# A change to a kernel

A Trainium2 kernel in raw Bass. Each change is traced through the code before it is run; then its result is given, and at the end why.

## The inputs

From the reference program:

~~~python
D_MODEL = 1024
BATCH = 1
SEQ = 256
DEPTH = 2
N_MEM = 256
D_MIX = D_MODEL
CONV_HEADS = 4
CONV_DIM = D_MIX // 4
CONV_WIDTH = 3
REC_HEADS = 4
REC_DIM = D_MIX // 2
REC_HEAD_DIM = REC_DIM // REC_HEADS
REC_EXPAND = 128
REC_FDIM = REC_HEADS * REC_EXPAND
CHUNK = 64
POOL_DIM = D_MIX - CONV_DIM - REC_DIM
POOL_WINDOWS = (2, 4, 8, 16)
POOL_GROUP = POOL_DIM // len(POOL_WINDOWS)
D_IN = 3 * CONV_DIM + 2 * REC_FDIM + 2 * REC_DIM + POOL_DIM
CA_HEADS = 4
CA_HEAD_DIM = D_MODEL // CA_HEADS
D_FF = 2816
ALPHA = (2.0 * DEPTH) ** 0.25
BETA = (8.0 * DEPTH) ** -0.25
LN_EPS = 1e-5
RMS_EPS = 1e-6
DEPTH_2 = 1
PLE_DIM = 256
LRU_WIDTH = D_MODEL
LRU_BLOCKS = 8
LRU_BLOCK = LRU_WIDTH // LRU_BLOCKS
CONV_WIDTH_2 = 4
LRU_C = 8.0
LRU_A_MIN = 0.9
LRU_A_MAX = 0.999
GLA_HEADS = 4
GLA_DK = D_MODEL // 2 // GLA_HEADS
GLA_DV = D_MODEL // GLA_HEADS
GLA_RANK = 16
GLA_TAU = 16.0
GLA_CHUNK = 64
N_EXPERTS = 32
TOP_K = 4
D_FF_2 = D_MODEL
SWIGLU_LIMIT = 7.0
SWIGLU_ALPHA = 1.702
def setup_inputs(seed=0):
    out = dict(first_inputs(seed))
    for name, value in second_inputs(seed + 1).items():
        if name != "x":
            out[name + "_2"] = value
    return out
def setup_inputs(seed=0):
    import zlib
    import numpy as np
    out = dict(_drawn_inputs(seed))
    spreads = {}
    factors = {'rec_norm_g': 4.74,
     'pool_scale': 3.691,
     'ln2_g_2': 8.66,
     'ln2_b_2': 8.146,
     'w_ple_gate_2': 23.656,
     'b_ple_gate_2': 200.0,
     'p_2': 5.97,
     'w_ple_2': 5.932}
    for name, (base, spread) in spreads.items():
        noise = np.random.default_rng([zlib.crc32(name.encode()), seed]).standard_normal(out[name].shape)
        drawn = base * np.exp(spread * noise) if base else spread * noise
        out[name] = __import__('jax').numpy.asarray(drawn.astype(out[name].dtype))
    for name, factor in factors.items():
        out[name] = (out[name] * factor).astype(out[name].dtype)
    return out
~~~

## The kernel

This version passes the check below. Parts that the changes do not touch are left out, as marked.

~~~python
from contextlib import ExitStack, contextmanager
import numpy as np
import concourse.bass as bass
from concourse import mybir
F32 = mybir.dt.float32
F32R = mybir.dt.float32r
U8 = mybir.dt.uint8
ALU = mybir.AluOpType
ACT = mybir.ActivationFunctionType
AX = mybir.AxisListType
P = 128
T = 256
TT = T // P
D = 1024
DT = D // P
LAYERS = 2
FF = 2816
CH = 256
NCH = FF // CH
RING = 12
# ... lines 21 to 26 left out
EXPERTS = 32
TOPK = 4
LIMIT = 7.0
CAP = 64
# ... lines 31 to 43 left out
WH, XH, XL, ML = 6, 9, 10, 11
LNP = {0: KT, 1: PR, 2: KT, 3: IG, "A": IG, "B": IG}
BDOWN, BUPROWS, ROUTER, BEFORE = 5120, TH + 1024, 20000, 20256
EXTRA = (1024, Y, XC, IG, V, R)
# ... lines 48 to 54 stand in the diff
    def __init__(self):
        self.place, self.per = {}, {}
        self.old_place, self.old_per = None, None
        self.slots = {}
# ... lines 59 to 63 left out
    def __init__(self, book, sem, key, unit=1):
        self.book, self.sem, self.key, self.unit = book, sem, key, unit
        self.n, self.loops = 0, []
    def add(self, name):
        self.n += 1
        assert (self.key, name) not in self.book.place, (self.key, name)
        self.book.place[self.key, name] = (self.n, tuple(self.loops))
        return self.sem
    def at(self, name, plus=0, **iters):
        if self.book.old_place is None:
            return 1
        n, loops = self.book.old_place[self.key, name]
        v = plus + n
        for loop in loops:
            per = self.book.old_per[self.key, loop]
            it = iters[loop] if loop in iters else self.book.iters[loop]
            if per and not (isinstance(it, int) and it == 0):
                v = v + it * per
        return v * self.unit
# ... lines 83 to 97 left out
class Fork:
# ... lines 99 to 102 left out
    def end(self, branch, offset):
        for i, ln in enumerate(self.lines):
            self.book.place[ln.key, (self.name, branch)] = (ln.n, ())
            if self.book.old_place is not None:
                ends = [self.book.old_place[ln.key, (self.name, b)][0] for b in ("few", "many")]
                if max(ends) > ln.n:
                    if ln.n > self.start[i]:
                        self.eng.wait_ge(ln.sem, ln.n + offset[i])
                    self.eng.sem_inc(ln.sem, max(ends) - ln.n)
            self.most[i] = max(self.most[i], ln.n)
            ln.n = self.start[i]
    def level(self, branch, ln):
        mark = (self.name, "level")
        self.book.place[ln.key, mark + (branch,)] = (ln.n, ())
        if self.book.old_place is not None:
            most = max(self.book.old_place[ln.key, mark + (b,)][0] for b in ("few", "many"))
            if most > ln.n:
                self.eng.wait_ge(ln.sem, ln.n)
                self.eng.sem_inc(ln.sem, most - ln.n)
# ... lines 122 to 144 left out
def program(nc, book, a):
    book.iters = {}
    with ExitStack() as ctx:
# ... lines 148 to 154 left out
        work_halves, at = {}, 0
# ... lines 156 to 163 left out
        hT = sb("hT", [P, DT, T])
        ident = sb("ident", [P, P])
# ... lines 166 to 183 left out
        ps = ctx.enter_context(nc.psum_tensor("ps", [P, 8, 512], F32))
        loaded = [line(f"loaded{s}", 16) for s in range(RING + len(EXTRA))]
        used = [line(f"used{s}") for s in range(RING + len(EXTRA))]
        emptied = [line(f"emptied{b}") for b in range(8)]
        pe_full = line("pe_full")
        act_done = line("act_done")
        dve_done = line("dve_done")
# ... lines 191 to 206 left out
        def w(off, size, shape=None, **kw):
            v = work[:, off:off + size]
            return v.rearrange(shape, **kw) if shape else v
# ... lines 210 to 220 left out
        xh = ring_halves[XH][:].rearrange("p (k t) -> p k t", k=DT)
        xl = ring_halves[XL][:].rearrange("p (k t) -> p k t", k=DT)
        mh = work_halves[MEMH][:].rearrange("p (k t) -> p k t", k=DT)
        ml = ring_halves[ML][:].rearrange("p (k t) -> p k t", k=DT)
# ... lines 225 to 254 left out
        def before_ln(tag):
            n, L = tag if len(tag) == 2 else (tag[0], 0)
            return {0: ("x",) if L == 0 else (3, L - 1), 1: (0, L), 2: (1, L), 3: (2, L), "A": (3, LAYERS - 1),
                    "B": ("A",)}[n]
        def cell(s):
            return ring[:, s, :] if s < RING else w(EXTRA[s - RING], SLOT)
# ... lines 261 to 266 stand in the diff
        def plain(eng):
            eng.sem_inc(passed, 1)
        block = ctx.enter_context(nc.Block())
        @block.sync
        def _(sp):
            xin = a["x"].rearrange("a (t p) n -> p (a t) n", p=P)
            sp.dma_start(ident[:], a["c_ident"]).then_inc(x_in[0].add("ident"), 16)
# ... lines 274 to 290 left out
            def load_pair(name, second, src):
# ... lines 292 to 305 left out
                elif s == RING + 2:
                    sp.wait_ge(h_ready.sem, h_ready.at(("h", ("A",))))
                    sp.wait_ge(dve_done.sem, dve_done.at("rows"))
                else:
                    sp.wait_ge(pe_full.sem, pe_full.at(("ple", 1, 1)))
                    sp.wait_ge(dve_done.sem, dve_done.at(("y", "g", 3)))
                lo, step = EXTRA[s - RING], EXTRA[s2 - RING] - EXTRA[s - RING]
                dst = w(lo, 2 * step, "p (s n) -> p s n", s=2)[:, :, 0:SLOT]
                sp.dma_start(dst, src.rearrange("p (s n) -> p s n", s=2)).then_inc(loaded[s].sem, 16)
            def columns(wt, c0):
                return wt.rearrange("(k p) n -> p k n", p=P)[:, :, c0:c0 + CH]
# ... lines 317 to 324 left out
            def params():
# ... lines 326 to 338 left out
                for nm, at in COLS_EVEN_ODD.items():
                    sp.dma_start(work[at:at + 4, Y + 384:Y + 640], a[nm].rearrange("a (k n) -> (a k) n", n=CH))\
# ... lines 341 to 351 left out
            def ffn(tag, wg, wu, wd):
# ... lines 353 to 356 left out
                def gate(c):
                    load((tag, "gate", c), g[:, L, :, c * CH:c * CH + CH], "p (k n) -> p k n", k=DT)
                def up(c):
                    load((tag, "up", c), u[:, L, :, c * CH:c * CH + CH], "p (k n) -> p k n", k=DT)
# ... lines 361 to 364 left out
                if tag[0] == "f2":
                    sp.wait_ge(pe_full.sem, pe_full.at(("sc", 3, L)))
# ... lines 367 to 383 left out
            for L in range(LAYERS):
# ... lines 385 to 388 left out
                def win_cols(name, c0):
                    load((name, L), win[:, L, :, c0:c0 + CH], "p (k n) -> p k n", k=DT)
                def full_cols(name, nm, c0):
                    load((name, L), wl(nm)[:, L, :, c0:c0 + CH], "p (k n) -> p k n", k=DT)
# ... lines 393 to 399 left out
                for j in range(4):
                    full_cols(f"ck{j}", "ca_k", CH * j)
# ... lines 402 to 407 left out
                sp.wait_ge(pe_full.sem, pe_full.at(("ms", "r", 1, L)))
                ln_params((1, L), lng, lnb, L * 4 + 1)
                for j in range(4):
                    full_cols(f"cq{j}", "ca_q", CH * j)
# ... lines 412 to 415 left out
            def cols2(name, c0):
                load(name, columns(win2, c0), "p (k n) -> p k n", k=DT)
            for j in range(4):
                cols2(f"xa{j}", CH * j)
            load("glr", win2.rearrange("(k p) n -> p k n", p=P)[:, :, 5120:5136], "p (k n) -> p k n", k=DT)
            for j in range(2):
                cols2(f"q{j}", 2048 + CH * j)
            cols2("k0", 2560)
            load("lrur", a["lru_w_r_2"].rearrange("a g c d -> c (a g) d"), "p (g d) -> p g d", g=8)
            cols2("k1", 2560 + CH)
# ... lines 426 to 434 left out
            for j in range(4):
                cols2(f"go{j}", 4096 + CH * j)
            for j in range(4):
                cols2(f"mb{j}", 6160 + CH * j)
            for j in range(4):
                cols2(f"ga{j}", 1024 + CH * j)
            sp.wait_ge(dve_done.sem, dve_done.at("scan"))
            ln_params(("A",), a["ln1_g_2"], a["ln1_b_2"])
# ... lines 443 to 448 left out
            for j in range(4):
                cols2(f"ma{j}", 5136 + CH * j)
# ... lines 451 to 455 left out
            sp.wait_ge(pe_full.sem, pe_full.at(("O", "g", 3)))
# ... lines 457 to 461 left out
            def expert(i, e):
                for k in range(0, DT, 2):
                    load_pair(weight(i, "u", k), weight(i, "u", k + 1), wup[:, e, k // 2, :])
                for j in range(0, 4, 2):
                    load_pair(weight(i, "d", j), weight(i, "d", j + 1), wdn[:, e, j // 2, :])
            pos[0] = 0
# ... lines 468 to 478 stand in the diff
            for j in range(4):
                load(f"pg{j}", rows(wpg, 2 * j), "p (k n) -> p k n", k=2)
            s = pos[0] % RING
# ... lines 482 to 495 left out
        def _(pe):
            for s in range(RING + len(EXTRA)):
                pe.sem_inc(used[s].sem, 1)
            for b in range(8):
                pe.sem_inc(emptied[b].sem, 1)
            def open_bank(b, name):
                emptied[b].add(name)
                pe.wait_ge(emptied[b].sem, emptied[b].at(name))
            def evacuated(b, name):
                pe.wait_ge(emptied[b].sem, emptied[b].at(name, 1))
# ... lines 506 to 511 left out
            def full(mm, name):
                mm.then_inc(pe_full.add(name), 1)
            def by_columns(name, bank, xhigh=xh, xlow=xl):
# ... lines 515 to 517 left out
                for pt in range(2):
                    for k in range(DT):
                        o = k * CH + pt * P
                        for n, (wt, x) in enumerate(((high, xhigh), (high, xlow), (low, xhigh))):
                            mm = pe.matmul(ps[:, bank, pt * T:pt * T + T], wt[:, o:o + P], x[:, k, :],
                                           start=(k == 0 and n == 0), stop=(k == DT - 1 and n == 2))
# ... lines 524 to 533 left out
            def by_rows(name, lhs, start=False, stop=False, opening=None, t0_event=None):
                pe.wait_ge(lo_done.sem, lo_done.at(name))
                for t in range(TT):
# ... lines 537 to 541 left out
                    if t == 0 and t0_event:
                        full(mm, t0_event)
# ... lines 544 to 546 left out
            def strip(tag, k):
                return bass.ds(CH * (k // 2) + k % 2, P, step=2) if tag[0] == "A" else slice(k * P, k * P + P)
            def transposes(tag, t, src):
# ... lines 550 to 552 left out
                for k in range(DT):
# ... lines 554 to 557 left out
                    mm = pe.transpose(ps[:, b + k // 4, (k % 4) * P:(k % 4) * P + P], src[:, t, strip(tag, k)],
                                      ident[:])
                full(mm, ("T", tag, t))
            def normed(tag, t):
                pe.wait_ge(dve_done.sem, dve_done.at(("hn", tag, t)))
            def turned_copied(tag, t):
                for b in range(2):
                    evacuated(t_bank(tag, t) + b, ("T", tag, t))
            def tail(tag, parts):
# ... lines 567 to 571 left out
                full(mm, ("t0", tag))
# ... lines 573 to 578 left out
            def first_pair(tag, pair):
                (a_name, a_bank), (b_name, b_bank) = pair
                def half(name, bank, t, pts):
                    for pt in pts:
                        for k in range(DT):
                            o = k * CH + pt * P
                            mm = pe.matmul(ps[:, bank, pt * T + t * P:pt * T + t * P + P],
                                           ring[:, slot_of[name], o:o + P], hT[:, k, t * P:t * P + P],
                                           start=(k == 0), stop=(k == DT - 1))
# ... lines 588 to 600 left out
            def whole_columns(name, bank):
                open_bank(bank, name)
                s = arrived(name)
                for pt in range(2):
                    for k in range(DT):
                        mm = pe.matmul(ps[:, bank, pt * T:pt * T + T],
                                       ring[:, s, k * CH + pt * P:k * CH + pt * P + P], hT[:, k, :],
                                       start=(k == 0), stop=(k == DT - 1))
# ... lines 609 to 611 left out
            def ffn(tag, before, after):
# ... lines 613 to 629 left out
                def turn_memory(t):
# ... lines 631 to 634 left out
                    for k in range(DT):
                        mm = pe.transpose(ps[:, b + k // 4, (k % 4) * P:(k % 4) * P + P],
                                          ring[:, s, t * D + k * P:t * D + k * P + P], ident[:])
                    if t == 0:
                        full(mm, ("T", "mem", 0))
                    else:
                        release(mm, "mem")
                for c in range(1, 9):
# ... lines 643 to 645 left out
                    if opening and c == 5:
                        pe.wait_ge(prm.sem, prm.at("all"))
                        open_bank(0, "params")
                        for b, n in enumerate((128, 102, 16)):
                            pe.transpose(ps[:, 0, b * P:b * P + n], work[0:n, Y + b * P:Y + b * P + P],
                                         ident[0:n, 0:n])
                        for r in range(2):
                            mm = pe.transpose(ps[:, 0, 272 + 8 * r:280 + 8 * r],
                                              work[0:8, bass.ds(Y + 384 + r, P, step=2)], ident[0:8, 0:8])
                        full(mm, "params")
# ... lines 656 to 662 left out
            def level(tag, lv):
# ... lines 664 to 668 left out
                if lv == 8:
                    open_bank(6, ("A", tag, lv, 0))
# ... lines 671 to 673 left out
                    full(mm, ("A", tag, lv, 0))
                    return
                for t in range(TT):
                    b = (6 if lv % 2 == 0 else 2) + t
                    open_bank(b, ("A", tag, lv, t))
# ... lines 679 to 761 left out
            def cross_attention(L):
# ... lines 763 to 772 left out
                def turn(hd, bank):
# ... lines 774 to 776 left out
                    for t in range(TT):
                        for mt in range(2):
                            mm = pe.transpose(ps[:, bank, mt * T + t * P:mt * T + t * P + P],
                                              prob[:, t, mt * P:mt * P + P], ident[:])
                    full(mm, ("pT", hd, L))
                def weighted(hd, turned_bank, bank):
                    evacuated(turned_bank, ("pT", hd, L))
# ... lines 784 to 790 left out
                    full(mm, ("co", hd, L))
                def mixed_ready(hd, bank):
                    evacuated(bank, ("co", hd, L))
# ... lines 794 to 830 left out
            for k in range(DT):
                mm = pe.matmul(ps[0:16, 0, 0:T], ring[:, s, k * 16:k * 16 + 16], hT[:, k, :],
                               start=(k == 0), stop=(k == DT - 1))
# ... lines 834 to 837 left out
            def lru(which, js, banks):
                s = arrived("lru" + which)
                for j, b in zip(js, banks):
# ... lines 841 to 845 left out
                    if j < 3:
                        full(mm, ("lru", which, j))
# ... lines 848 to 854 left out
            evacuated(0, "glr")
            s = arrived("glg")
            for j in range(2):
# ... lines 858 to 862 left out
                if j == 0:
                    full(mm, ("zg", 0))
# ... lines 865 to 872 left out
            evacuated(1, "q0")
            evacuated(2, "q1")
            evacuated(3, "k0")
            evacuated(2, "k1")
# ... lines 877 to 882 left out
            for b in range(4, 8):
                evacuated(b, "v")
            outputs(g, 8, w(V, 2048, "p (t n) -> p t n", t=TT))
            by_columns("ga3", 1)
            for j in range(2):
# ... lines 888 to 894 left out
                full(mm, ("ms", "g", j))
# ... lines 896 to 916 left out
            after = ("A",)
# ... lines 918 to 921 left out
            full(mm, ("t0", after))
# ... lines 923 to 928 left out
            def router(t):
# ... lines 930 to 932 left out
                for k in range(DT):
                    mm = pe.matmul(ps[:, 2 * t, 0:32], hT[:, k, t * P:t * P + P], w(ROUTER + k * 32, 32),
                                   start=False, stop=(k == DT - 1))
                full(mm, ("router", t))
            def embedding(t, half):
# ... lines 938 to 942 left out
                full(mm, ("ple", t, half))
# ... lines 944 to 946 left out
            for t in range(TT):
                for kt in range(2):
                    mm = pe.transpose(ps[:, 1, kt * T + t * P:kt * T + t * P + P],
                                      w(PTOK + t * 256 + kt * P, P), ident[:])
            full(mm, "ptok")
            pe.wait_ge(tables.sem, tables.at("all"))
            router(0)
            evacuated(1, "ptok")
# ... lines 955 to 959 left out
            for r in range(4):
                mm = pe.transpose(ps[:, 3, r * P:r * P + P], work[:, bass.ds(BUPROWS + r, P, step=4)], ident[:])
            full(mm, "bup")
# ... lines 963 to 971 left out
            full(mm, "pos")
            embedding(1, 1)
            open_bank(1, "gT")
            pe.wait_ge(dve_done.sem, dve_done.at("gates"))
# ... lines 976 to 990 stand in the diff
            def whole_rows(name, lhs, is_first, is_last, here=False):
                s = slot_of[name] if here else arrived(name)
                for kk in range(2):
                    for t in range(TT):
                        for half in range(2):
                            mm = pe.matmul(ps[:, 4 + 2 * t + half, :], lhs(kk, t),
# ... lines 997 to 1009 stand in the diff
                        lo = half * CAP
                        mm = pe.matmul(ps[:, 4 + 2 * t + half, :], work[lo:lo + CAP, GGT + t * P:GGT + t * P + P],
                                       work[lo:lo + CAP, YS:YS + 512], start=False, stop=False,
                                       skip_group_check=True)
                    if name == "end few":
                        full(mm, (name, t))
                if name != "end few":
                    full(mm, name)
            def few():
# ... lines 1019 to 1026 stand in the diff
                        for x in range(2):
                            for lo, c0 in ((0, 0), (CAP, D)):
                                mm = pe.matmul(ps[lo:lo + CAP, x, :],
                                               work[:, XG + k * CAP:XG + k * CAP + CAP],
                                               cell(s)[:, c0 + 512 * x:c0 + 512 * x + 512],
                                               start=(k == 0), stop=(k == DT - 1))
# ... lines 1033 to 1038 stand in the diff
                    for f in range(4):
                        mm = pe.transpose(ps[:, x, f * P:f * P + P],
                                          gut[:, bass.ds(512 * x + f, P, step=4)], ident[:])
# ... lines 1042 to 1048 stand in the diff
                    full(mm, (ph, "GT"))
                def down(ph):
                    open_bank(3, (ph, "y"))
                    for j in range(4):
# ... lines 1053 to 1056 left out
                        for kk in range(2):
                            f = 2 * j + kk
                            for half in range(2):
                                mm = pe.matmul(ps[half * CAP:half * CAP + CAP, 3, :],
                                               work[:, ACTS + f * CAP:ACTS + f * CAP + CAP],
                                               cell(s)[:, kk * D + half * 512:kk * D + half * 512 + 512],
                                               start=(f == 0), stop=(f == DT - 1))
                        mm.then_inc(used[s].sem, 1)
# ... lines 1065 to 1083 stand in the diff
                def gate_up(ph, j):
                    for what, bank, c0 in (("g", 2 * (j % 2), 0), ("u", 2 * (j % 2) + 1, D)):
                        open_bank(bank, (ph, "all", what, j))
                        for pt in range(2):
                            o = c0 + 512 * (j // 2) + 2 * (j % 2) + pt
                            for k in range(DT):
# ... lines 1090 to 1092 left out
                                mm = pe.matmul(ps[:, bank, pt * T:pt * T + T], cell(s)[:, bass.ds(o, P, step=4)],
                                               hT[:, k, :], start=(k == 0), stop=(k == DT - 1))
                                if (j, what, pt) == (3, "u", 1):
                                    mm.then_inc(used[s].sem, 1)
                        if (j, what) != (3, "u"):
                            full(mm, (ph, "all", what, j))
# ... lines 1099 to 1103 left out
                def expert(ph):
                    gate_up(ph, 0)
                    gate_up(ph, 1)
                    open_acc((ph, "moe"))
                    down(ph, 0)
                    gate_up(ph, 2)
                    down(ph, 1)
# ... lines 1111 to 1121 stand in the diff
                        b = 4 + 2 * t + half
                        open_bank(b, "summed")
                        mm = pe.matmul(ps[:, b, :], ident[:], hn[:, t, half * 512:half * 512 + 512],
                                       start=True, stop=True)
                    full(mm, ("end many", t))
            def gate_biases(branch):
                row = arrived("bpg")
                for b in range(4):
                    open_bank(b, ("pg", branch))
                    o = 512 * (b % 2)
                    mm = pe.matmul(ps[:, b, :], ones[0:1, :], ring[0:1, row, o:o + 512], start=True, stop=False)
                mm.then_inc(used[row].sem, 1)
# ... lines 1134 to 1141 stand in the diff
            n = pe.value_load(most[0:1, 0:1])
            with pe.If(n < CAP + 1):
                few()
                gate_biases("few")
                fork.end("few", [0] * 9)
            with pe.Else():
                many()
                gate_biases("many")
                fork.end("many", [0] * 9)
# ... lines 1151 to 1170 left out
            full(mm, ("pg", 0))
            turned_copied(last, 1)
            for half in range(2):
                for j in range(4):
                    mm = gate_part(1, half, j)
                full(mm, ("pg", 1, half))
        @block.scalar
        def _(act):
            def done(ins, name):
                ins.then_inc(act_done.add(name), 1)
            def mine(name):
                act.wait_ge(act_done.sem, act_done.at(name))
            def copy_out(bank, dst, src=None):
                nc.scalar.copy(dst, ps[:, bank, :] if src is None else src).then_inc(emptied[bank].sem, 1)
            def pe_group(name):
                act.wait_ge(pe_full.sem, pe_full.at(name))
# ... lines 1187 to 1197 left out
            def evac_T(tag, t, gname=None, i=None):
                pe_group(("T", tag, t))
                b = t_bank(tag, t)
                tok = slice(t * P, t * P + P)
                if gname is None:
                    copy_out(b, hT[:, 0:4, tok], ps[:, b, :].rearrange("p (k t) -> p k t", k=4))
# ... lines 1204 to 1216 left out
            def turned_p():
                pe_group("ptok")
                copy_out(1, w(PTURN, 512))
            def ln(tag, gname, i, between=None):
                parts = tail_of(tag)
                for t in range(TT):
# ... lines 1223 to 1228 left out
                    if tag[0] != "A":
# ... lines 1230 to 1232 left out
            def ffn(tag):
# ... lines 1234 to 1244 left out
                def memory_high(t):
                    b = 2 - 2 * t
                    if t == 0:
                        pe_group(("T", "mem", 0))
# ... lines 1249 to 1255 left out
                for c in range(1, 11):
# ... lines 1257 to 1262 left out
                    if opening and c == 5:
                        pe_group("params")
# ... lines 1265 to 1282 left out
            def squares(tag, units):
                for j in range(units // 2):
                    pe_group(("O", tag, j))
                    done(nc.scalar.activation(work[:, PR + 512 * j:PR + 512 * j + 512], ps[:, obank(tag, j), :],
                                              ACT.Square), ("sq", tag, j))
            def roots(names, n, eps, bank=0):
                for j, name in enumerate(names):
                    pe_group(name)
                    nc.scalar.activation(work[:, Q + 512 * j:Q + 512 * j + 512], ps[:, bank + j, :], ACT.Sqrt,
                                         bias=epsc[:, eps:eps + 1], scale=1.0 / n).then_inc(emptied[bank + j].sem, 1)
            def mix(L):
# ... lines 1294 to 1298 left out
                for j in range(2):
                    slot_used(act, (f"rq{j}", L))
                    copy_out(2 + j, work[:, Q + 512 * j:Q + 512 * j + 512])
                    next_high((f"rq{j}", L))
                slot_used(act, ("cc", L))
                copy_out(0, w(CC, 512))
# ... lines 1305 to 1308 left out
                copy_out(0, w(CC, 512))
                next_high(("cb", L))
                slot_used(act, ("pu", L))
                copy_out(1, w(PU, 544, "p (g t) -> p g t", g=2)[:, :, 16:272],
# ... lines 1313 to 1316 left out
                for t in range(TT):
                    copy_out(4 + t, work[:, V + 512 * t:V + 512 * t + 512])
                next_high(("ri1", L))
                act.wait_ge(h_ready.sem, h_ready.at(("h", (0, L))))
                for j in range(4):
                    slot_used(act, (f"ck{j}", L))
                    copy_out(j % 2, work[:, KT + 512 * j:KT + 512 * j + 512])
                    next_high((f"ck{j}", L))
                pe_group(("pool", L))
# ... lines 1326 to 1349 left out
                for t in range(TT):
                    if t == 0:
                        pe_group(("cv", L))
                    else:
                        slot_used(act, ("cv3", L))
                    for half in range(2):
                        copy_out(4 + 2 * t + half, valm[:, t, half * 512:half * 512 + 512])
                next_high(("cv3", L))
                next_high(("wo0", L))
            def cross_attention(L):
                def q_copy(j):
                    slot_used(act, (f"cq{j}", L))
                    copy_out(2 + j % 2, work[:, Q + 512 * j:Q + 512 * j + 512])
# ... lines 1363 to 1371 left out
                def turned(hd, bank):
                    pe_group(("pT", hd, L))
                    copy_out(bank, w(FK + 512 * (hd % 2), 512))
                def mixed_high(hd, bank):
                    pe_group(("co", hd, L))
# ... lines 1377 to 1414 left out
            for j in range(4):
                slot_used(act, f"xa{j}")
                copy_out(j, xa[:, 2 * j:2 * j + 2, 3:259], ps[:, j, :].rearrange("p (g t) -> p g t", g=2))
# ... lines 1418 to 1426 left out
            def k_copy(j):
                slot_used(act, f"k{j}")
                copy_out(3 - j, work[:, K + 512 * j:K + 512 * j + 512])
            def lru_gate(which, js, banks, off, bias):
                for j, b in zip(js, banks):
                    if j < 3:
                        pe_group(("lru", which, j))
# ... lines 1434 to 1458 left out
            for hd in range(HEADS):
                if hd == 0:
                    pe_group(("zg", 0))
# ... lines 1462 to 1478 left out
            for b in range(4, 8):
                t, half = (b - 4) // 2, b % 2
                copy_out(b, work[:, V + t * D + half * 512:V + t * D + half * 512 + 512])
# ... lines 1482 to 1521 left out
            ln(("A",), ("ln1_g_2", "ln1_b_2"), 0, turned_p)
# ... lines 1523 to 1527 left out
            pe_group("bup")
            nc.scalar.copy(w(BUP, 512, "p (i r) -> p r i", r=4), ps[:, 3, :].rearrange("p (r i) -> p r i", r=4))\
                .then_inc(emptied[3].sem, 1)
            def embedded(t, half):
                pe_group(("ple", t, half))
                copy_out(4 + 2 * t + half, w(PLE + t * D + half * 512, 512))
            embedded(0, 0)
            embedded(0, 1)
            embedded(1, 0)
# ... lines 1537 to 1576 stand in the diff
            with act.If(n < CAP + 1):
                few()
                fork.end("few", [0])
            with act.Else():
                many()
                fork.end("many", [0])
# ... lines 1583 to 1595 left out
            pe_group(("pg", 0))
            gate(0, 0)
            gate(0, 1)
            for half in range(2):
                pe_group(("pg", 1, half))
# ... lines 1601 to 1603 left out
        def _(dve):
            v = nc.vector
            links = [0]
            def done(ins, name):
                ins.then_inc(dve_done.add(name), 1)
# ... lines 1609 to 1615 left out
            def pe_group(name):
                dve.wait_ge(pe_full.sem, pe_full.at(name))
# ... lines 1618 to 1630 left out
            def evac_T(tag, t, gname=None, i=None):
                pe_group(("T", tag, t))
# ... lines 1633 to 1647 left out
            def acc_name(tag):
                return {0: ("acc", ("f1", tag[-1])), 1: ("wo", tag[-1]), 2: ("co", tag[-1]),
                        3: ("acc", ("f2", tag[-1])), "A": "w2o"}[tag[0]]
# ... lines 1651 to 1658 left out
            def ln(tag, gname, i, alpha, between=None):
                parts = tail_of(tag)
                dve.wait_ge(h_ready.sem, h_ready.at(("h", before_ln(tag))))
                for t in range(TT):
                    if t == 0:
                        pe_group(("t0", tag))
# ... lines 1665 to 1680 left out
                    if tag[0] != "A":
                        x_low(tag, t)
                if tag[0] != "A":
# ... lines 1684 to 1749 left out
            def factors(tag, lv):
# ... lines 1751 to 1753 left out
                if lv >= 2:
                    pe_group(("A", tag, lv - 1, 1))
# ... lines 1756 to 1764 left out
            def scores_out(tag, lv):
                for t in range(TT):
                    pe_group(("A", tag, lv, t))
# ... lines 1768 to 1771 left out
            def last_scores(tag):
                pe_group(("A", tag, 8, 0))
                v.tensor_copy(w(AX_, 512), ps[:, 6, :]).then_inc(emptied[6].sem, 1)
                bank_empty(6, ("A", tag, 8, 0))
# ... lines 1776 to 1844 left out
            def cross_attention(L):
                def negmax(hd):
                    b = hd % 2
                    pe_group(("sc", hd, L))
# ... lines 1849 to 2004 left out
            def best(t):
                lg, top, at = w(LOGIT + 32 * t, 32), w(TOP + 16 * t, 8), w(TOP + 16 * t + 8, 8)
                chosen = w(CHOSEN + 32 * t, 32)
                pe_group(("router", t))
# ... lines 2009 to 2017 left out
                                                 in1=chosen, op0=ALU.is_equal, op1=ALU.add)
                    if j < TOPK - 1:
                        link(ins)
# ... lines 2021 to 2028 stand in the diff
            dve.wait_ge(lnp_in.sem, lnp_in.at((("A",), 1)))
            done(v.tensor_tensor(h[:, 1, :], hn[:, 1, :], w(LNP["A"], D), ALU.mult), "scaled")
            done(best(1), "chosen")
# ... lines 2032 to 2042 left out
            done(v.tensor_tensor(h[:, 1, :], h[:, 1, :], w(LNP["A"] + D, D), ALU.add), "rows")
            pe_group("pos")
# ... lines 2045 to 2055 left out
            def at_expert(i, at, n=1):
                return work[:, bass.ds(i + at, n)] if not isinstance(i, int) else work[:, at + i:at + i + n]
            def of_expert(i, o):
                return [at_expert(i, at + 32 * o) for at in (POS, CHOSEN, GATES)]
            def select(i, name):
                for t in range(TT):
                    pos, chosen, _ = of_expert(i, t)
                    ins = v.tensor_scalar(w(GS + t * CAP, CAP), w(IOTA, CAP), pos, chosen, ALU.is_equal, ALU.mult)
                ins.then_inc(sel_ready.add(name), 1)
            select(0, "sel0")
            def few():
                def expert(ph, e):
                    dve.wait_ge(pe_full.sem, pe_full.at((ph, "gut", 0), -1))
# ... lines 2069 to 2075 stand in the diff
                    for x in range(2):
                        pe_group((ph, "gut", x))
                        bg, bu = (at_expert(e * 16, BUP + o + 4 * x, 4).rearrange("p (f o) -> p f o", o=1)
                                  .broadcast_to([P, 4, CAP]) for o in (0, 8))
                        gh, uh = (w(o + 256 * x, 256) for o in (GH, UH))
                        tiles = lambda ap: ap.rearrange("p (f c) -> p f c", f=4)
                        gu = ps[:, x, :].rearrange("p (f c) -> p f c", f=4)
                        link(v.tensor_tensor(tiles(gh), gu[:, :, 0:CAP], bg, ALU.add))
                        done(v.tensor_scalar(gh, gh, LIMIT, None, ALU.min), (ph, "gh", x))
                        v.tensor_tensor(tiles(uh), gu[:, :, CAP:P], bu, ALU.add).then_inc(emptied[x].sem, 1)
                        bank_empty(x, (ph, "gut", x))
                        link(v.tensor_scalar(uh, uh, LIMIT, -LIMIT, ALU.min, ALU.max))
                        link(v.scalar_tensor_tensor(out=uh, in0=uh, scalar=1.0, in1=gh, op0=ALU.add, op1=ALU.mult))
# ... lines 2089 to 2099 stand in the diff
                mine("rows")
                biases_out()
                def swish(ph, e, j):
# ... lines 2103 to 2106 left out
                    pe_group((ph, "all", "g", j))
                    for kk in range(2):
                        ins = v.tensor_scalar(gh[:, kk * T:kk * T + T], ps[:, g, kk * T:kk * T + T],
                                              at_expert(e * 16, BUP + 2 * j + kk), LIMIT, ALU.add, ALU.min)
                    ins.then_inc(emptied[g].sem, 1)
                    if j < 3:
                        pe_group((ph, "all", "u", j))
                    else:
                        slot_used(dve, weight(ph, "u", DT - 1))
                    for kk in range(2):
                        ins = v.tensor_scalar(uh[:, kk * T:kk * T + T], ps[:, g + 1, kk * T:kk * T + T],
                                              at_expert(e * 16, BUP + 8 + 2 * j + kk), LIMIT, ALU.add, ALU.min)
# ... lines 2119 to 2125 left out
                def expert(ph, e):
                    for j in range(4):
                        swish(ph, e, j)
                    slot_used(dve, weight(ph, "d", 3))
                    for t in range(TT):
                        for half in range(2):
                            b = 4 + 2 * t + half
                            x = hn[:, t, half * 512:half * 512 + 512]
                            v.scalar_tensor_tensor(out=x, in0=ps[:, b, :], scalar=at_expert(e, GATES + 32 * t),
# ... lines 2135 to 2145 stand in the diff
                few()
                fork.end("few", [0])
            with dve.Else():
                many()
                fork.end("many", [0])
# ... lines 2151 to 2171 left out
            dve.wait_ge(h_ready.sem, h_ready.at(("h", ("A",))))
            pe_group(("end few", 0))
            joined(0)
            statistics(0)
            pe_group(("end few", 1))
# ... lines 2177 to 2198 left out
        def _(pool):
            g = nc.gpsimd
            def done(ins, name):
                ins.then_inc(pool_done.add(name), 1)
# ... lines 2203 to 2206 left out
            def residual(tag):
                at = LNP[tag[0]]
                pool.wait_ge(lnp_in.sem, lnp_in.at((tag, 1)))
                if tag[0] not in ("A", "B"):
                    pool.wait_ge(dve_done.sem, dve_done.at(("xlow", tag, 1)))
                for t in range(1 if tag[0] == "A" else TT):
# ... lines 2213 to 2215 left out
                    if t == 1 or tag[0] == "A":
# ... lines 2217 to 2220 left out
            pool.sem_inc(h_ready.add(("h", ("x",))), 1)
# ... lines 2222 to 2259 left out
                pool.wait_ge(emptied[j % 2].sem, emptied[j % 2].at(f"mb{j}", 1))
                x = gob[:, 512 * j:512 * j + 512]
                done(g.tensor_tensor(x, x, work[:, TH + 512 * (j % 2):TH + 512 * (j % 2) + 512], ALU.mult), ("mb", j))
            residual(("A",))
LOGIT, CHOSEN, GATES, GT, POS, GS, GG, TOP = 0, 64, 128, 192, 448, 640, 768, 20512
IOTA = BEFORE + P
BUP, GGT, XG, YS, ACTS = 3072, 3584, 4096, 4608, 5120
GH, UH, SG = 6144, 6656, 7168
ACTT, SGB = 3584, 11776
GUT = ACTT
_SHAPES = {}
_INS = ['x', 'mem', 'ffn1_gate', 'ffn1_up', 'ffn1_down', 'w_in', 'conv_w', 'rec_lb', 'rec_norm_g', 'pool_w',
        'pool_scale', 'w_out', 'ca_q', 'ca_k', 'ca_v', 'ca_o', 'ffn2_gate', 'ffn2_up', 'ffn2_down', 'ln_g', 'ln_b',
# ... lines 2273 to 2275 left out
def constants():
# ... lines 2277 to 2285 left out
    return {"c_ident": np.eye(P, dtype=np.float32), "c_mask": mask,
            "c_moe": np.stack([(s < t).astype(np.float32), np.broadcast_to((t % CAP).astype(np.float32), (P, P))], 1),
# ... lines 2288 to 2303 left out
~~~

## The check

Each version is built for the chip and then run in the instruction-level simulator with its race detector on. The run must end, and the outputs must be finite and agree with the reference within bounds. A version can fail by a data race, a semaphore race, a deadlock, NaN or inf, wrong values, a read of memory that it has not written, or a refusal by the build. The simulator fills memory that was never written with NaN and refuses most reads of bytes that still belong to an earlier tile. The race detector takes semaphore waits and drains, with what follows from them, as order. Queue order serves between TensorE's matmuls and transposes, except in the row-tile case below; on another engine it does not order a compute instruction's write after an earlier compute instruction's read, whatever the distance. It also counts as data races, when nothing orders them, two engines on one PSUM bank and 32-partition quadrant, reads included; two matmuls from different row tiles of one tiling mode into one bank and quadrant; and two Pool instructions in which different Q7 cores both read or both write the same 16 partitions, the cores being counted from each operand's start partition. A wait on an engine's compute instruction covers its earlier compute instructions. Most reads of SBUF or PSUM bytes last written under another tensor's name are refused, padding included.

## Change 1, to the kernel above

~~~diff
--- before.py
+++ after.py
@@ -48,7 +48,7 @@
 CELLS = (6, 7, 8, 9, 10, 11, 0, 1, 12, 13, 2, 3, 4, 5, 14, 15, 16, 17)
 TURN = len(CELLS) // 6
 TURNS = (EXPERTS - 2) // TURN
-TAIL = (TURN, TURN + 1)
+HEAD, LAST = 0, TURN + 1
 PTOK, PTURN, PLE = AA, AA + 512, TH
 FIRST_PAIR = WH
 class Book:
@@ -261,6 +261,7 @@
         def weight(i, what, k):
             return ("moe", i, what, k)
         gut = hT[:].rearrange("p k t -> p (k t)")
+        rows_of = gut[:, 1024:1536]
         def slot_used(eng, name, plus=0, **iters):
             s = slot_of[name]
             eng.wait_ge(used[s].sem, used[s].at(name, plus + 1, **iters))
@@ -468,11 +469,11 @@
             sp.wait_ge(dve_done.sem, dve_done.at(("y", "g", 3)))
             sp.dma_start(work[0:32, BDOWN:BDOWN + 1024], a["b_down_2"].rearrange("a e n -> (a e) n"))\
                 .then_inc(bias_in.add("bdown"), 16)
+            expert(HEAD, 0)
             with counted(book, sp, "e", TURNS, loaded + used) as e:
-                for i in range(TURN):
+                for i in range(1, LAST):
                     expert(i, e * TURN + i)
-            for i in TAIL:
-                expert(i, TURN * TURNS + i - TURN)
+            expert(LAST, EXPERTS - 1)
             pos[0], size[0] = 0, RING
             load("bpg", a["b_ple_gate_2"], None, part=1)
             wpg = a["w_ple_gate_2"].rearrange("a k n -> (a k) n")
@@ -976,15 +977,16 @@
             for t in range(TT):
                 mm = pe.transpose(ps[0:32, 1, t * P:t * P + P], work[:, GATES + t * 32:GATES + t * 32 + 32], ident[:])
             full(mm, "gT")
-            def expert_biases():
+            def expert_biases(branch):
                 evacuated(1, "gT")
                 pe.wait_ge(bias_in.sem, bias_in.at("bdown"))
                 for t in range(TT):
                     for half in range(2):
-                        open_bank(4 + 2 * t + half, "bd")
+                        open_bank(4 + 2 * t + half, ("bd", branch))
                         mm = pe.matmul(ps[:, 4 + 2 * t + half, :], work[0:32, GT + t * P:GT + t * P + P],
                                        work[0:32, BDOWN + half * 512:BDOWN + half * 512 + 512], start=True, stop=True)
-                full(mm, "bd")
+                if branch == "many":
+                    full(mm, "bd")
             def open_acc(name):
                 for b in range(4, 8):
                     open_bank(b, name)
@@ -997,13 +999,13 @@
                                            cell(s)[:, kk * D + half * 512:kk * D + half * 512 + 512],
                                            start=(is_first and kk == 0), stop=(is_last and kk == 1))
                 mm.then_inc(used[s].sem, 1)
-            def gather(name):
+            def gather_rows(name):
                 open_bank(2, name)
-                for k in range(DT):
-                    for t in range(TT):
-                        mm = pe.matmul(ps[:, 2, k * CAP:k * CAP + CAP], h[:, t, strip(("A",), k)],
-                                       work[:, GS + t * CAP:GS + t * CAP + CAP], start=(t == 0), stop=(t == TT - 1))
-                mm.then_inc(pe_full.add(name), 1)
+                for t in range(TT):
+                    for half in range(2):
+                        mm = pe.matmul(ps[half * CAP:half * CAP + CAP, 2, :], work[:, GS + t * CAP:GS + t * CAP + CAP],
+                                       h[:, t, half * 512:half * 512 + 512], start=(t == 0), stop=(t == TT - 1))
+                full(mm, name)
             def combine(name):
                 for t in range(TT):
                     for half in range(2):
@@ -1019,8 +1021,6 @@
                 def gate_up(ph):
                     for x in range(2):
                         open_bank(x, (ph, "gu", x))
-                    copied = (ph, "GT") if ph == TAIL[-1] else (ph, "xg")
-                    pe.wait_ge(emptied[2].sem, emptied[2].at(copied))
                     for k in range(DT):
                         name = weight(ph, "u", k)
                         s = arrived(name) if k % 2 == 0 else slot_of[name]
@@ -1033,6 +1033,13 @@
                             if k == DT - 1 and x == 0:
                                 full(mm, (ph, "gu", 0))
                         mm.then_inc(used[s].sem, 1)
+                def rows_turned(name, turned_name):
+                    evacuated(2, name)
+                    open_bank(0, turned_name)
+                    for b in range(4):
+                        mm = pe.transpose(ps[:, 0, b * P:b * P + P],
+                                          rows_of[:, bass.ds(CH * (b // 2) + b % 2, P, step=2)], ident[:])
+                    full(mm, turned_name)
                 def turned(ph, x):
                     pe.wait_ge(emptied[x].sem, emptied[x].at((ph, "gu", x), 1))
                     emptied[x].add((ph, "gut", x))
@@ -1042,7 +1049,7 @@
                     full(mm, (ph, "gut", x))
                 def gates_turned(ph):
                     open_bank(2, (ph, "GT"))
-                    if ph == TAIL[-1]:
+                    if ph == LAST:
                         pe.wait_ge(dve_done.sem, dve_done.at("last gates"))
                     for t in range(TT):
                         mm = pe.transpose(ps[:, 2, t * P:t * P + P], work[:, GG + t * P:GG + t * P + P], ident[:])
@@ -1065,19 +1072,25 @@
                 def expert(ph):
                     gate_up(ph)
                     turned(ph, 0)
-                    if ph != TAIL[-1]:
+                    if ph != LAST:
                         pe.wait_ge(sel_ready.sem, sel_ready.at((ph, "sel")))
-                        gather((ph, "xg"))
+                        gather_rows((ph, "xg"))
                     turned(ph, 1)
-                    combine((ph, "back"))
+                    if ph == HEAD:
+                        expert_biases("few")
+                    else:
+                        combine((ph, "back"))
+                    if ph != LAST:
+                        rows_turned((ph, "xg"), (ph, "xgt"))
                     gates_turned(ph)
                     down(ph)
+                rows_turned("xg0", "xgt0")
+                expert(HEAD)
                 with counted(book, pe, "few", TURNS, emptied + [pe_full], "e"):
-                    for i in range(TURN):
+                    for i in range(1, LAST):
                         expert(i)
-                for i in TAIL:
-                    expert(i)
-                evacuated(3, (TAIL[-1], "y"))
+                expert(LAST)
+                evacuated(3, (LAST, "y"))
                 fork.level("few", pe_full)
                 combine("end few")
             def many():
@@ -1111,11 +1124,12 @@
                     gate_up(ph, 3)
                     down(ph, 2)
                     down(ph, 3)
+                expert_biases("many")
+                expert(HEAD)
                 with counted(book, pe, "many", TURNS, emptied + [pe_full], "e"):
-                    for i in range(TURN):
+                    for i in range(1, LAST):
                         expert(i)
-                for i in TAIL:
-                    expert(i)
+                expert(LAST)
                 fork.level("many", pe_full)
                 for t in range(TT):
                     for half in range(2):
@@ -1134,8 +1148,7 @@
             pe.wait_ge(h_ready.sem, h_ready.at(("h", ("A",))))
             pe.wait_ge(dve_done.sem, dve_done.at("rows"))
             pe.wait_ge(sel_ready.sem, sel_ready.at("sel0"))
-            gather("xg0")
-            expert_biases()
+            gather_rows("xg0")
             pe.wait_ge(dve_done.sem, dve_done.at("most"))
             lines = emptied + [pe_full]
             fork = Fork(book, pe, "experts", lines)
@@ -1537,40 +1550,49 @@
             pe_group("gT")
             nc.scalar.copy(work[0:32, GT:GT + T], ps[0:32, 1, 0:T]).then_inc(emptied[1].sem, 1)
             embedded(1, 1)
-            pe_group("xg0")
-            copy_out(2, w(XG, 512))
             def few():
+                def columns_back(name):
+                    pe_group(name)
+                    copy_out(0, w(XG, 512, "p (x b c) -> p b x c", x=2, b=4),
+                             ps[:, 0, :].rearrange("p (b x c) -> p b x c", b=4, x=2))
                 def expert(ph):
                     pe_group((ph, "gu", 0))
                     copy_out(0, gut[:, 0:512])
                     slot_used(act, weight(ph, "u", DT - 1))
                     copy_out(1, gut[:, 512:1024])
-                    if ph != TAIL[-1]:
+                    if ph != LAST:
                         pe_group((ph, "xg"))
-                        copy_out(2, w(XG, 512))
+                        copy_out(2, rows_of)
                     for x in range(2):
                         act.wait_ge(dve_done.sem, dve_done.at((ph, "gh", x)))
                         done(nc.scalar.activation(w(SG + 256 * x, 256), w(GH + 256 * x, 256), ACT.Sigmoid,
                                                   scale=SIG_ALPHA), (ph, "sig", x))
+                    if ph != LAST:
+                        columns_back((ph, "xgt"))
                     pe_group((ph, "GT"))
                     nc.scalar.copy(w(GGT, 256), ps[:, 2, 0:256]).then_inc(emptied[2].sem, 1)
                     slot_used(act, weight(ph, "d", 3))
                     copy_out(3, w(YS, 512))
+                pe_group("xg0")
+                copy_out(2, rows_of)
+                columns_back("xgt0")
+                expert(HEAD)
                 with counted(book, act, "few", TURNS, [act_done], "e"):
-                    for i in range(TURN):
+                    for i in range(1, LAST):
                         expert(i)
-                for i in TAIL:
-                    expert(i)
+                expert(LAST)
             def many():
                 def expert(ph):
                     for j in range(4):
                         act.wait_ge(emptied[2 * (j % 2)].sem, emptied[2 * (j % 2)].at((ph, "all", "g", j), 1))
                         done(nc.scalar.activation(w(SG, 512), w(GH, 512), ACT.Sigmoid, scale=SIG_ALPHA), (ph, "sg", j))
+                pe_group("xg0")
+                act.sem_inc(emptied[2].sem, 1)
+                expert(HEAD)
                 with counted(book, act, "many", TURNS, [act_done], "e"):
-                    for i in range(TURN):
+                    for i in range(1, LAST):
                         expert(i)
-                for i in TAIL:
-                    expert(i)
+                expert(LAST)
             act.wait_ge(dve_done.sem, dve_done.at("most"))
             fork = Fork(book, act, "experts", [act_done])
             n = act.value_load(most[0:1, 0:1])
@@ -2021,8 +2043,6 @@
                 return ins
             def first_half():
                 dve.wait_ge(tables.sem, tables.at("all"))
-                v.memset(w(GGT, 256), 0.0)
-                done(v.memset(w(YS, 512), 0.0), "clear")
             ln(("A",), ("ln1_g_2", "ln1_b_2"), 0, ALPHA2, first_half)
             link(best(0))
             mine(("hn", ("A",), 1))
@@ -2069,7 +2089,7 @@
                     for t in range(TT):
                         pos, _, gate = of_expert(e, t)
                         ins = v.tensor_scalar(w(GG + t * P, P), w(IOTA, P), pos, gate, ALU.is_equal, ALU.mult)
-                    if ph == TAIL[-1]:
+                    if ph == LAST:
                         done(ins, "last gates")
                     else:
                         select(e + 1, (ph, "sel"))
@@ -2089,11 +2109,11 @@
                         dve.wait_ge(act_done.sem, act_done.at((ph, "sig", x)))
                         done(v.tensor_tensor(w(ACTS + 256 * x, 256), uh, w(SG + 256 * x, 256), ALU.mult),
                              (ph, "acts", x))
+                expert(HEAD, 0)
                 with counted(book, dve, "few", TURNS, [dve_done, sel_ready], "e") as e:
-                    for i in range(TURN):
+                    for i in range(1, LAST):
                         expert(i, e * TURN + i)
-                for i in TAIL:
-                    expert(i, TURN * TURNS + i - TURN)
+                expert(LAST, EXPERTS - 1)
             def many():
                 pe_group("bd")
                 dve.wait_ge(h_ready.sem, h_ready.at(("h", ("A",))))
@@ -2135,11 +2155,11 @@
                                                    in1=x, op0=ALU.mult, op1=ALU.add).then_inc(emptied[b].sem, 1)
                     for b in range(4, 8):
                         bank_empty(b, (ph, "moe"))
+                expert(HEAD, 0)
                 with counted(book, dve, "many", TURNS, [dve_done], "e") as e:
-                    for i in range(TURN):
+                    for i in range(1, LAST):
                         expert(i, e * TURN + i)
-                for i in TAIL:
-                    expert(i, TURN * TURNS + i - TURN)
+                expert(LAST, EXPERTS - 1)
             fork = Fork(book, dve, "experts", [dve_done])
             n = dve.value_load(most[0:1, 0:1])
             with dve.If(n < CAP + 1):
~~~

### Trace

1. Hunks in order.
- Constants: `TAIL` becomes `HEAD, LAST = 0, TURN + 1`.
- `rows_of = gut[:, 1024:1536]`, inside hT.
- Sync: expert 0 before the loop, then bodies 1..3, then `LAST`; touches the ring cells and `loaded`/`used`.
- `expert_biases(branch)`: opens banks 4-7 as `("bd", branch)`; `bd` is signalled on pe_full only in many.
- `gather_rows`: bank 2, now row-major, halves on partitions 0-63 and 64-127.
- few `gate_up`: loses a wait on emptied[2]. New `rows_turned`: bank 0.
- PE few `expert`: biases in HEAD in place of combine, and `rows_turned` added. PE many: biases first.
- Before the branch only `gather_rows("xg0")` is left.
- ACT: `columns_back`, bank 0 to XG; rows copy of bank 2; `sem_inc` on emptied[2] in many.
- DVE: the clears of GGT and YS removed; loops re-split.

2. Expert indices. `CELLS` has 18 entries, so TURN = 3, TURNS = 10, LAST = 4. The loop passes `e * TURN + i` with i = 1..3: e=0 gives 1,2,3; e=5 gives 16,17,18; e=9 gives 28,29,30. HEAD is 0 and LAST is 31, so every expert is used once. An expert loads 8 up cells and 4 down cells. HEAD moves the position 0 to 12, a loop body moves 36 = 2*18 and returns to 12, and LAST starts at 12. Static slots stay consistent on each trip. The waits inside lines 292 to 305 are left out.

3. Does the new gather give the right layout? For half x, bank 2 holds slot c at partition 64x + c, with column d meaning feature 512x + d. Both halves accumulate over t with `start=(t == 0)`, in different quadrants, so neither start clears the other's bits (the Trainium skill's PSUM page puts the zero region at bank and written quadrants). `rows_turned` takes columns 256*(b//2) + b%2 + 2p, so bank 0 holds at b*128 + x*64 + c the feature 512x + 256*(b//2) + b%2 + 2p. That is `strip(("A",), k)` for k = 4x + b. `columns_back` stores it at x*256 + b*64 + c = k*CAP + c, which is what gate_up reads at `XG + k * CAP`. The last strided column is 257 + 254 = 511, inside 512. The layout closes.

4. Is rows_of free? gut copies fill 0:1024 and rows_of 1024:1536. ACT overwrites it only after `pe_group("xg0")`, which covers the earlier PE reads of hT, and later after `pe_group((ph, "xg"))`, which follows the previous `rows_turned` on PE. The many branch needs hT intact, and there ACT only does `act.sem_inc(emptied[2].sem, 1)`. Closed.

5. Removed wait in `gate_up`. It protected XG, copied from bank 2. XG now comes from bank 0, and `open_bank(x, (ph, "gu", x))` with x=0 waits for the previous bank 0 evacuation, which is the `columns_back` copy. The overwrite of XG follows `(ph, "xgt")`, later on PE than the gate_up reads. For LAST the preceding evacuation is expert 30's xgt copy. Closed.

6. Can the few branch deadlock? PE runs gate_up, turned 0, gather_rows, turned 1, biases or combine, then `evacuated(2, name)` and `open_bank(0, turned_name)`. ACT copies gu 0, gu 1 and xg without waiting for DVE. DVE needs gut 0, which is already issued, and releases bank 0 with `uh`; its sigmoid wait is met by ACT after the xg copy. ACT then reaches xgt. PE's `open_bank(2, (ph, "GT"))` needs only the xg copy. No cycle. DVE's `bank_empty(0, ...)` precedes `(ph, "gh", 1)` in DVE order, and ACT waits for that before its increment in `columns_back`, so this increment is ordered after it.

7. Is the clear of GGT and YS still needed? It fed HEAD's combine, and HEAD now calls `expert_biases("few")` instead. The next expert's combine reads GGT and YS written by ACT during HEAD. Not needed. Combine uses `start=False` on banks 4-7, which the biases opened with `start=True`. Closed.

8. Moving the biases moves their reads in time. Who else owns those bytes? The matmul reads `work[0:32, BDOWN + half * 512:BDOWN + half * 512 + 512]` with BDOWN = 5120, thus columns 5120 to 6143. The constants at the end give ACTS = 5120, and DVE writes `w(ACTS + 256 * x, 256)` on all partitions: 5120 to 5375 for x=0 and 5376 to 5631 for x=1. Same tensor, same bytes on partitions 0 to 31. Before the change the biases were issued ahead of the branch, so every few-branch gut event followed them on PE.

9. What orders the HEAD write of ACTS against the HEAD biases? On PE: gu 0, gut 0, xg, gut 1, then `expert_biases("few")`, then xgt. On DVE, for x=0: `pe_group((ph, "gut", 0))`, the bias and clamp steps, the wait for `(ph, "sig", 0)`, then the write. ACT's sigmoid follows its wait for `(ph, "xg")` and DVE's gh. All of these PE events precede the biases on PE, so none covers them. For x=1 the wait is `(ph, "gut", 1)`, also before them. In the few branch the biases signal nothing: `if branch == "many": full(mm, "bd")`. PE's biases, for their part, wait for gT, bdown and banks 4-7, and for no acts event. Neither direction is ordered.

10. Does the first read hide it by time? No wait does. x=0 needs only gut 0, and the biases stand behind gut 1, so DVE may store activations over b_down rows before PE reads them; the sums would then be wrong too. PE reading against a DVE write with no semaphore is a data race whichever lands first.

11. Many branch: `pe_group("bd")` on DVE still precedes its work after the biases, and bank 2's xg0 is released by ACT. No fault there. In few, `Fork.end` now waits on emptied[4..7] at the count `open_bank` already met, so it does not block. Whether `joined` increments those lines is left out.

12. Weighing. The layout, ring, bank 0 and deadlock questions close. The fault is BDOWN and ACTS sharing columns 5120-5631 of work, with HEAD's biases read unordered against DVE's ACTS writes. It is present on every schedule of the few branch; it would be missed only if some expert exceeded 64 tokens and the many branch ran, while the average load is 256*4/32 = 32. Wrong values could follow, but the race is the expected first report.

Verdict before the run: it fails with a data race (chance of passing: 6 in 100).

### Result

The version failed with a data race.

~~~text
RaceCondition: Single-core race (core 0)
WRITE(work) without proper synchronization with prior op READ(work) which is PE instruction #9309, but this WRITE is only synchronized with PE instructions through #9302.
Prior Instruction I-11075 :  PE Matmult wait:S[emptied6]>=32 out=[dt.float32@ps_set+3072:[[4096, 128], [1, 512]]] in=[dt.float32@work_set+5120:[[20804, 32], [1, 512]], dt.float32@work_set+320:[[20804, 32], [1, 128]]] start_tensor_calc=True stop_tensor_calc=True tile_size=(32, 128) tile_position=(0, 0) 
Current Instruction I-16066 : DVE TensorTensor wait:S[act_done]>=125 out=[dt.float32@work_set+5120:[[20804, 128], [1, 256]]] in=[dt.float32@work_set+6656:[[20804, 128], [1, 256]], dt.float32@work_set+7168:[[20804, 128], [1, 256]]] op=AluOpType.mult  update:S[dve_done]++1
Prior Instruction Traceback:
  File 
~~~

## Trying a fix

Steps 8 and 9 found it: the READ, PE #9309, is a bias matmul at work+5120 (`BDOWN`, tile_size 32 by 128); the WRITE is DVE's x=0 `ACTS` product, covered only through PE #9302. The biases must precede HEAD's `gut` 0 on PE. The traceback is cut.

~~~diff
--- before.py
+++ after.py
@@ -1077,7 +1077,5 @@
                         gather_rows((ph, "xg"))
                     turned(ph, 1)
-                    if ph == HEAD:
-                        expert_biases("few")
-                    else:
+                    if ph != HEAD:
                         combine((ph, "back"))
                     if ph != LAST:
@@ -1085,4 +1083,5 @@
                     gates_turned(ph)
                     down(ph)
+                expert_biases("few")
                 rows_turned("xg0", "xgt0")
                 expert(HEAD)
~~~

DVE's wait for HEAD's `gut` 0 now covers all four bias matmuls before either `ACTS` write. Each bank is still opened once for the biases and no pe_full event moves, so counts stay. ACT finishes the `embedded` copies before the branch and sync issues `bdown` before `expert(HEAD, 0)`, so the earlier waits cannot deadlock. The main risk is a second fault that stopped behind this first report, perhaps in the new bank 0 or fork counts. Chance of passing: 84 in 100.

The patched version passed the check.

The run confirms that the moved bias matmuls clear the reported race; the patched version was not run on a chip. This cures the fault and gives up only the biases' place between HEAD's `turned(ph, 1)` and `rows_turned`. The try's "must precede HEAD's `gut` 0" is too strong: by the printed waits a place between that transpose and `gather_rows` would also serve, though it was not run, since DVE reaches the gather through `(ph, "sig", 0)`. The many branch is not shown to have run.

## Why change 1 failed

The deciding rule comes from the message and the check: DVE's write needs a wait that covers TensorE's earlier read of the same bytes. Before the change the biases stood ahead of the branch on PE, so the `gut` event that DVE waits for covered them. A chip can be harmed: the Trainium skill's architecture page calls unsynchronised access by two engines a real hazard, and an early write would replace b_down rows. That harm is not run.

The trace in hindsight. The verdict was right, and steps 8 and 9 decided it. The x=1 write that step 9 adds is not named by the message. Step 10's "x=0 needs only gut 0" is too narrow: as step 9 says, that write also waits for `(ph, "sig", 0)`, and through it for the `(ph, "xg")` gather. Its conclusion stands, since that gather too precedes the biases on PE. The patched version supports the closings on layout, ring order, bank 0, the removed clears and deadlock in the few branch, since it changes only where that branch issues the biases. Step 11 on the many branch is not shown to have run, and it left `joined` open as omitted; step 2 left the load waits open. Step 6's "without waiting for DVE" holds only for ACT's own waits: PE issues the `(ph, "xg")` gather only after `(ph, "sel")`, which DVE's `select` signals. No cycle follows, since `select` comes before DVE's wait for `gut` 0 and needs only the PE event before it.

To carry over. When matmuls are moved later on TensorE, check which other engine later writes the bytes of their operands, under whatever name, and whether its waits, direct or through another engine, still cover the moved reads.
